# Two-layer trunk: full attention with retention, then windowed sink attention, both gated

A Trainium2 kernel in Tile, and a series of changes to it. Each change is traced through the code, then its result is given.

The kernel runs a first layer of attention heads and retention heads and a second layer of windowed attention with sinks, each followed by a gated output projection. Projections use operands split into a high and a low `float32r` part, kept per feature chunk and block group in `X`. `pipeline` walks over blocks: `front` computes the softmax tiles, `Back.T` transposes them, `Back.PV` accumulates the output one key block later, and `fill.step()` feeds projection and gate pieces into TensorE between them. Tags such as `Q`, `T`, `E`, `wg` and `wraw` share a fixed number of slots, and `ps_p` rotates over three PSUM banks. Gates and block outputs pass through DRAM tiles (`g_c`, `o_c`, `x2T_d`), so a read is correct only where its store stands earlier in program order.

## The inputs

The reference program's inputs, by name, type and shape:

~~~text
x_prompt: float32 [1, 1024, 1024]
x_sample: float32 [1, 512, 1024]
norm_g: float32 [2, 1024]
w_in_ab: float32 [1, 1024, 2816]
qk_norm_a: float32 [1, 2, 64]
ret_decay: float32 [1, 2, 4]
w_out_ab: float32 [1, 1024, 1024]
w_in_c: float32 [1, 1024, 2304]
sink_c: float32 [1, 16]
w_out_c: float32 [1, 1024, 1024]
rel_bias: float32 [32, 16]
final_norm: float32 [1024]
~~~

## The kernel

This version passes the check below. Parts that the changes do not touch are left out, as marked.

~~~python
import numpy as np
import concourse.bass as bass
import concourse.tile as tile
from concourse import mybir
from concourse.masks import make_identity
from concourse._compat import with_exitstack
F32 = mybir.dt.float32
F32R = mybir.dt.float32r
AF = mybir.ActivationFunctionType
ALU = mybir.AluOpType
AX = mybir.AxisListType
PSUM = bass.MemoryType.PSUM
DRAM = bass.MemoryType.DRAM
P = 128
D = 1024
KT = D // P
NB = 12
SEQS = ((0, 8), (8, 12))
NG = 3
GB = 4
CW = 256
ORDER = (2, 0, 1)
BLOCKS = tuple(t * GB + j for t in ORDER for j in range(GB))
PAIRS = tuple(b // 2 for b in BLOCKS[::2])
EPS = 1e-6
PRE_A = 23
POST_A = 2
LAG_B = 4
RATE_C, RATE_T = 3.40, 3.40
NEG = -1e30
@with_exitstack
def trunk_kernel(ctx, tc, x, xT, wab, woab, wc, woc, gT, qkg, ret, sink, relb, fng,
# ... lines 33 to 35 left out
    const = ctx.enter_context(tc.tile_pool(name="const", bufs=1))
    xp = ctx.enter_context(tc.tile_pool(name="xp", bufs=1))
    wp = ctx.enter_context(tc.tile_pool(name="wp", bufs=1))
    st = ctx.enter_context(tc.tile_pool(name="st", bufs=1))
    wk = ctx.enter_context(tc.tile_pool(name="wk", bufs=1))
    pp = ctx.enter_context(tc.tile_pool(name="pp", bufs=1, space=PSUM))
    dr = ctx.enter_context(tc.tile_pool(name="dr", bufs=1, space=DRAM))
    BUFS = dict(E=12, S4=3, S2=3, H=4, Q=8, T=2, O=2)
    SIZE = dict(E=512, S4=1024, S2=512, H=512, Q=512, T=512, O=512)
    def buf(tag, name, n=None, dt=F32):
        t = wk.tile([P, SIZE[tag]], dt, tag=tag, name=name, bufs=BUFS[tag])
        return t if n is None else t[:, :n]
    def ps_s(name):
        return pp.tile([P, 512], F32, tag="s", name=name, bufs=5)
    def ps_t(name):
        return pp.tile([P, 512], F32, tag="s", name=name, bufs=5)
    ring = dict(all=[0, 1, 2], fill=[0, 1, 2], out=[0, 1, 2], i=0)
    def ps_p(name, use="fill"):
        free = ring[use]
        ring["i"] = next(i % 3 for i in range(ring["i"] + 1, ring["i"] + 4) if i % 3 in free)
        return pp.tile([P, 512], F32, tag=f"pj{ring['i']}", name=name, bufs=1)
    def ps_any(name):
        return ps_p(name, "all")
    def small(name, n, bufs=2):
        return st.tile([P, n], F32, tag=name, name=name, bufs=bufs)
    order = mybir.DependencyInfo(mybir.DependencyClass.NoSync, mybir.DependencyReason.DATA)
    pace = dict(after=None, marks=[], lag=5)
    def mark(i):
        pace["marks"].append(i.ins.name)
    def paced(fn):
        m = pace["marks"]
        pace["after"] = m[-1 - pace["lag"]] if len(m) > pace["lag"] else None
        fn()
        pace["after"] = None
    def mm(ps, lhsT, rhs, start, stop):
        i = nc.tensor.matmul(ps, lhsT=lhsT, rhs=rhs, start=start, stop=stop)
        if pace["after"] is not None:
            tc.add_manual_dep(i.ins, pace["after"], order, reason="a filler keeps to its place in the pipeline")
            pace["after"] = None
        return i
    def bcast(ap, n):
        return bass.AP(ap.tensor, ap.offset, [[0, P], [1, n]])
    def rstd_of(ss, n, width, r=None):
        ms = small("ms", 8, 3)[:, :width]
        nc.vector.tensor_scalar(ms, ss, 1.0 / n, EPS, ALU.mult, ALU.add)
        if r is None:
            r = small("rstd", 8, 4)[:, :width]
        nc.gpsimd.tensor_tensor(r, ms, nhalf[:, :width], ALU.pow)
        return r
    def scale_pool(o, i, s):
        nc.gpsimd.tensor_scalar(o, i, s, 1.0, ALU.mult, ALU.mult)
    def split(hi, lo, src, scale, pool=False):
        if scale is None:
            nc.scalar.activation(hi, src, AF.Copy)
            nc.vector.tensor_tensor(lo, src, hi.bitcast(F32), ALU.subtract)
        else:
            if pool:
                scale_pool(hi, src, scale)
            else:
                nc.scalar.activation(hi, src, AF.Copy, scale=scale)
            nc.vector.scalar_tensor_tensor(lo, src, scale, hi.bitcast(F32), ALU.mult, ALU.subtract)
    X = {}
    def new_x(k, t):
        for s in "hl":
            X[s, k, t] = xp.tile([P, 512], F32R, tag=f"x{s}{k}{t}", name=f"x{s}{k}{t}")
    def split_x(src, k, t, scale, pool=False):
        new_x(k, t)
        split(X["h", k, t], X["l", k, t], src, scale, pool)
    def load_w(arr, c, tag, lo=None, hook=None, ks=range(KT), raws=None):
        ts = {}
        for i in (k // 2 for k in ks[::2]):
            if raws is None:
                raw = wp.tile([P, 2 * CW], F32, tag="wraw", name="wraw", bufs=2)
                dma(out=raw, in_=arr[c, :, 2 * i:2 * i + 2, :].rearrange("p k n -> p (k n)"))
            else:
                raw = raws[i]
            w = wp.tile([P, 2, 2 * CW], F32R, tag=tag, name=tag, bufs=4)
            nc.gpsimd.tensor_scalar(w[:, 0, :], raw, 1.0, 1.0, ALU.mult, ALU.mult)
            (lo or nc.gpsimd).tensor_tensor(w[:, 1, :], raw, w[:, 0, :].bitcast(F32), ALU.subtract)
            ts[i] = w
            if hook is not None:
                hook(i)
        def get(s, k, a=0, n=CW):
            o = (k % 2) * CW + a
            return ts[k // 2][:, s, o:o + n]
        return get
    def proj_tm_k(ps, w, b, k, ks=range(KT)):
        t, o = b // GB, (b % GB) * P
        xh, xl = X["h", k, t][:, o:o + P], X["l", k, t][:, o:o + P]
        mm(ps, xh, w(0, k), k == ks[0], False)
        mm(ps, xh, w(1, k), False, False)
        mm(ps, xl, w(0, k), False, k == ks[-1])
    def proj_tm(ps, w, b, ks=range(KT)):
        for k in ks:
            proj_tm_k(ps, w, b, k, ks)
    def proj_pair(w, b, name):
        ps = ps_any(name)
        for j in range(2):
            proj_tm(ps[:, j * CW:(j + 1) * CW], w, b + j)
        return ps
    def proj_fm_k(ps, w, a, t, k, ks=range(KT)):
        mm(ps, w(0, k, a, P), X["h", k, t], k == ks[0], False)
        mm(ps, w(0, k, a, P), X["l", k, t], False, False)
        mm(ps, w(1, k, a, P), X["h", k, t], False, k == ks[-1])
    def transpose(o, i):
        return nc.tensor.transpose(o, i, ident)
    def sumsq(src, acc):
        junk = buf("O", "junk", src.shape[-1])
        nc.scalar.activation(junk, src, AF.Square, accum_out=acc)
    def block_rstd(parts, r=None):
        ss = small("ss", 4, 4)[:, :len(parts)]
        for i, p in enumerate(parts):
            sumsq(p, ss[:, i:i + 1])
        tot = small("ssum", 1, 4)
        nc.vector.tensor_reduce(tot, ss, AX.X, ALU.add)
        return rstd_of(tot, D, 1, r)
    def to_x(blocks, t, layer):
        for k in range(KT):
            ps = ps_t("trx")
            for j in range(GB):
                transpose(ps[:, j * P:(j + 1) * P], blocks[j][k // 4][:, (k % 4) * P:(k % 4 + 1) * P])
            split_x(ps, k, t, g_sb[:, layer * KT + k:layer * KT + k + 1])
    def load_block(src, name, tag="E"):
        hs = []
        for i in range(2):
            h = buf(tag, f"{name}{i}")
            dma(out=h, in_=src[:, i * 512:(i + 1) * 512])
            hs.append(h)
        return hs
    stored, gated, owed = {}, set(), []
    def settle():
        while owed:
            owed.pop(0)()
    def gate_pieces(w, j, k, t, gd, od, scale):
        ps = ps_p("psg")
        for kk in range(KT):
            proj_fm_k(ps, w, j * P, t, kk)
            if kk == 3:
                settle()
            if kk < KT - 1:
                yield
        with tc.high_priority():
            if scale is None:
                th = z = buf("T", "th")
                src = ps
            else:
                src = z = buf("T", "gz")
                nc.vector.tensor_tensor(z, ps, scale(t), ALU.mult)
                th = buf("T", "th")
            nc.scalar.activation(th, src, AF.Tanh, scale=0.5)
            if scale is None:
                nc.vector.scalar_tensor_tensor(z, th, 1.0, src, ALU.add, ALU.mult)
            else:
                nc.gpsimd.tensor_scalar(th, th, 1.0, 1.0, ALU.add, ALU.mult)
                nc.gpsimd.tensor_tensor(z, th, z, ALU.mult)
        if stored.get((id(od), k, t)) == GB:
            o = buf("T" if scale is None else "Q", "go")
            dma(out=o, in_=od[k][t])
            gated.add((id(gd), k, t))
            def product():
                nc.gpsimd.tensor_tensor(z, z, o, ALU.mult)
                dma(out=gd[k][t], in_=z)
            owed.append(product)
        else:
            dma(out=gd[k][t], in_=z)
        yield
    def gate_stream(warr, c0, gd, od, chunks, scale=None):
        for c in chunks:
            w = load_w(warr, c0 + c, "wg")
            for t in ORDER:
                for j in range(2):
                    yield from gate_pieces(w, j, 2 * c + j, t, gd, od, scale)
        settle()
    class Fill:
        def __init__(self, gen, rate):
            self.gens, self.rate, self.acc = [gen], rate, 0.0
        def step(self):
            self.acc += self.rate
            while self.acc >= 1.0:
                self.acc -= 1.0
                paced(self.one)
        def one(self):
            while self.gens:
                try:
                    return next(self.gens[0])
                except StopIteration:
                    self.gens.pop(0)
        def rest(self):
            while self.gens:
                self.one()
    def stage(name):
        s = wp.tile([P, 2, 2 * CW], F32R, tag="wg", name=name, bufs=4)
        return s[:, 0, :].bitcast(F32), s[:, 1, :].bitcast(F32)
    def mix_fm(t, ks, od, gd):
        for k in ks:
            o, g = stage("mo")
            if (id(gd), k, t) in gated:
                dma(out=o, in_=gd[k][t])
            else:
                dma(out=o, in_=od[k][t])
                dma(out=g, in_=gd[k][t])
                nc.gpsimd.tensor_tensor(o, o, g, ALU.mult)
            split_x(o, k, t, 0.5)
            yield
    def out_proj_fm(t, warr, ks, res, dst, finish, prev, lo, keep=False):
        acc = buf("T", "acc")
        ys = []
        for c in range(4):
            w = load_w(warr, c, "w", lo, None, ks)
            for a in range(2):
                k = 2 * c + a
                y, sq = (buf("Q", "y"), stage("sq")[0]) if keep else stage("y")
                dma(out=y, in_=res(k))
                ys.append(y)
                ps = ps_p("pso")
                for kk in ks:
                    proj_fm_k(ps, w, a * P, t, kk, ks)
                    if kk != ks[-1]:
                        yield
                for side in ahead[:1] + (prev or []):
                    next(side, None)
                nc.vector.tensor_tensor(y, ps, y, ALU.add)
                if not keep:
                    dma(out=dst[k][t], in_=y)
                nc.scalar.activation(sq if k else acc, y, AF.Square)
                if k:
                    nc.gpsimd.tensor_tensor(acc, acc, sq, ALU.add)
                yield
        dg, one = stage("dg")
        nc.gpsimd.memset(one[:, :P], 1.0)
        ps = ps_s("ssq")
        for j in range(GB):
            mm(ps[:, j:j + 1], acc[:, j * P:(j + 1) * P], one[:, 0:1], True, True)
        r = rstd_of(ps[:, :GB], D, GB)
        ps = ps_s("R")
        for j in range(GB):
            nc.vector.tensor_scalar(dg[:, j * P:(j + 1) * P], ident, r[:, j:j + 1], None, ALU.mult)
            mm(ps[:, j * P:(j + 1) * P], one[:, :P], dg[:, j * P:(j + 1) * P], True, True)
        rb = buf("T", "rb")
        nc.scalar.activation(rb, ps, AF.Copy)
        yield
        def fin():
            for k in range(KT):
                y = ys[k]
                if not keep:
                    y = stage("yn")[0] if prev is None else buf("Q", "yn")
                    dma(out=y, in_=dst[k][t])
                finish(t, k, y, rb)
                yield
        if prev is None:
            late.append(fin())
        else:
            yield from fin()
    late, ahead = [], []
    def drain(gens):
        while gens:
            for _ in gens.pop():
                pass
    def out_proj(t, warr, ks, res, finish):
        def fetch(c):
            raws = {}
            for i in (k // 2 for k in ks[::2]):
                raws[i] = buf("E", "wraw")
                dma(out=raws[i], in_=warr[c, :, 2 * i:2 * i + 2, :].rearrange("p k n -> p (k n)"))
            return raws
        def convert(c, raws):
            return load_w(warr, c, "wg" if c % 2 else "w", nc.vector, None, ks, raws)
        with tc.high_priority():
            ws = [convert(0, None)]
        x1 = [load_block(res(t * GB + j), "xr") for j in range(GB)]
        raws = fetch(1)
        for c in range(4):
# ... lines 308 to 319 left out
    def scratch(name):
        return [[dr.tile([P, 512], F32, name=f"{name}{k}{t}")[:] for t in range(NG)] for k in range(KT)]
    o_ab, g_ab, o_c, g_c = scratch("oab"), scratch("gab"), scratch("oc"), scratch("gc")
    x1_d = {b: dr.tile([P, D], F32, name=f"x1d{b}")[:] for b in range(GB, 2 * GB)}
    x1T_d, x2T_d = scratch("x1T"), scratch("x2T")
    q_d = [[dr.tile([P, CW], F32, name=f"qd{g}_{b}")[:] for b in range(NB)] for g in range(2)]
    tabq_d = dr.tile([P, 1024], F32, name="tabqd")[:].rearrange("p (f b d) -> p f b d", f=2, b=8)
    brow_d = dr.tile([16, 512], F32, name="browd")[:]
    btab_d = dr.tile([16, P, 512], F32, name="btabd")[:]
    sp_d = {(n, g, i): dr.tile([P, 1024 if i == 0 else 512], F32, name=f"sp{n}{g}{i}")[:]
            for n in ("ak", "av", "ch", "cl", "cv") for g in range(2) for i in range(2)}
    ident = const.tile([P, P], F32, name="ident")
    make_identity(nc, ident)
    nhalf = const.tile([P, 8], F32, name="nhalf")
    nc.vector.memset(nhalf, -0.5)
    g_sb = const.tile([P, 3 * KT], F32, name="g_sb")
    lg = const.tile([P, 8], F32, name="lg")
    kdec = const.tile([P, 8], F32, name="kdec")
    cdec = const.tile([P, 8], F32, name="cdec")
    sink_s = const.tile([P, 16], F32, name="sink_s")
    rs = const.tile([P, NB], F32, name="rs")
    nc.vector.memset(rs, 0.0)
    def fetch_xt(t, k):
        xt = buf("Q", "xt")
        dma(out=xt, in_=xT[k][:, t * 512:(t + 1) * 512])
        return xt
    def load_xt(t, k, xt=None):
        split_x(fetch_xt(t, k) if xt is None else xt, k, t, g_sb[:, k:k + 1], t == 2)
    def block_stats(t):
        for b in range(t * GB, t * GB + GB):
            block_rstd(load_block(x[b], "xb", "H"), rs[:, b:b + 1])
# ... lines 351 to 362 left out
    def rope_table(i):
        tab = buf("S4", "tab").rearrange("p (f b d) -> p f b d", f=2, b=8)
        dma(out=tab, in_=ropeA)
        qk = buf("E", "qkg_s", 128)
        dma(out=qk, in_=bcast(qkg[i:i + 1], 128))
        if i == 0:
            nc.vector.tensor_scalar(qk, qk, 0.125, None, ALU.mult)
        for f in range(2):
            nc.vector.tensor_tensor(tab[:, f], tab[:, f], qk[:, f * 64:f * 64 + 64].unsqueeze(1)
                                    .to_broadcast([P, 8, 64]), ALU.mult)
        return tab
# ... lines 374 to 387 left out
    def seq_tiles(dt, *names):
        return [[buf("S4", n + "0", None, dt), buf("S2", n + "1", None, dt)] for n in names]
    def at(pair, b):
        return pair[0][:, b * P:(b + 1) * P] if b < 8 else pair[1][:, (b - 8) * P:(b - 7) * P]
    def group(pair, t):
        return pair[0][:, t * 512:(t + 1) * 512] if t < 2 else pair[1]
    def spill(pair, name):
        for i in range(2):
            dma(out=sp_d[name, 1, i], in_=pair[i].bitcast(F32))
    def unspill(pair, name, i):
        nc.gpsimd.dma_start(out=pair[i], in_=sp_d[name, 1, i])
# ... lines 399 to 413 left out
    def q_pieces_a(g, w, tab, filler):
        for p in PAIRS if filler else range(NB // 2):
            b = 2 * p
            ps = (ps_p if filler else ps_any)("psq")
            for j in range(2):
                for k in range(KT):
                    proj_tm_k(ps[:, j * CW:(j + 1) * CW], w, b + j, k)
                    if k % 2 and (j, k) != (1, KT - 1):
                        yield
            z, tb = stage("zq") if filler else (buf("E", "zq"), None)
            for j in range(2):
                nc.scalar.activation(z[:, j * CW:(j + 1) * CW], ps[:, j * CW:(j + 1) * CW], AF.Copy,
                                     scale=rs[:, b + j:b + j + 1])
            if filler:
                rope_norm(z.rearrange("p (b h d) -> p b h d", b=2, h=4), tb, 4, b % 8, tab)
            for j in range(2):
                dma(out=q_d[g][b + j], in_=z[:, j * CW:(j + 1) * CW])
            yield
    def q_late(p):
        z, tb = buf("E", "zq"), buf("H", "tbq")
        for j in range(2):
            dma(out=z[:, j * CW:(j + 1) * CW], in_=q_d[0][2 * p + j])
        tab = buf("Q", "tabs", 256).rearrange("p (f b d) -> p f b d", f=2, b=2)
        pos = (2 * p) % 8
        dma(out=tab, in_=tabq_d[:, :, pos:pos + 2, :])
        rope_norm(z.rearrange("p (b h d) -> p b h d", b=2, h=4), tb, 4, 0, tab)
        for j in range(2):
            dma(out=q_d[0][2 * p + j], in_=z[:, j * CW:(j + 1) * CW])
    def kv_pair(p):
        z = kv_raw[p]
        for j in range(2):
            nc.scalar.activation(z[:, j], z[:, j], AF.Copy, scale=rs[:, 2 * p + j:2 * p + j + 1])
        k = z[:, :, 0]
        rope_norm(k, buf("H", "tbk", 256), 2, (2 * p) % 8, rk)
# ... lines 448 to 495 left out
    def v4(t):
        return t.rearrange("p (b i) -> p b i", b=GB)
    def b_proj(w, b0):
        zs = []
        for j in range(0, GB, 2):
            ps = proj_pair(w, b0 + j, "psb")
            z = buf("E", "z")
            for i in range(2):
                nc.scalar.activation(z[:, i * CW:(i + 1) * CW], ps[:, i * CW:(i + 1) * CW], AF.Copy,
                                     scale=rs[:, b0 + j + i:b0 + j + i + 1])
            zs.append(z.rearrange("p (b d) -> p b d", b=2))
        return zs
    bmarks = []
    def retention(h, w, b0, b1):
        n = b1 - b0
        stt = buf("S4" if n == 8 else "S2", "stt").rearrange("p (b e) -> p b e", e=P)
# ... lines 512 to 516 left out
        for i0 in parts:
# ... lines 518 to 556 left out
            tiles.append((vs, qfb, sT))
        return lambda: retain(h, b0, n, parts, tiles, stt, kvs)
    def retain(h, b0, n, parts, tiles, stt, kvs):
        for i in range(n - 1):
            nc.vector.scalar_tensor_tensor(stt[0:64, i + 1, :], stt[0:64, i, :], cdec[0:64, h:h + 1],
                                           kvs[i // GB][0:64, i % GB, :], ALU.mult, ALU.add)
            j = n - 1 - i
            nc.vector.scalar_tensor_tensor(stt[64:128, j - 1, :], stt[64:128, j, :], cdec[64:128, 4 + h:5 + h],
                                           kvs[j // GB][64:128, j % GB, :], ALU.mult, ALU.add)
        for i0, (vs, qfb, sT) in zip(parts, tiles):
            po = ps_t("po")
            pov = v4(po)
            for j in range(GB):
                mm(pov[:, j, :], sT[:, j, :], vs[j], True, False)
                mm(pov[:, j, :], qfb[:, j, :], stt[:, i0 + j, :], False, True)
            sq = buf("O", "sq")
            nc.scalar.activation(sq, po, AF.Square)
            ss = small("ssa", 8)[:, :GB]
            nc.vector.tensor_reduce(ss, v4(sq), AX.X, ALU.add)
            r = rstd_of(ss, P, GB)
            on = v4(buf("O", "on"))
            nc.vector.tensor_tensor(on, pov, r.unsqueeze(2).to_broadcast([P, GB, P]), ALU.mult)
            pt = ps_t("pto")
            for j in range(GB):
                transpose(v4(pt)[:, j, :], on[:, j, :])
            oT = buf("H", "oT")
            nc.scalar.activation(oT, pt, AF.Copy)
            dma(out=o_ab[4 + h][(b0 + i0) // GB], in_=oT)
            stored[id(o_ab), 4 + h, (b0 + i0) // GB] = GB
    def bias_table():
        oh = buf("H", "oh")
        dma(out=oh[:32], in_=onehot)
        rb = buf("H", "rb", 16)
        dma(out=rb[:32], in_=relb)
        wm = buf("H", "wm")
        dma(out=wm[:16], in_=wmask)
        pb = ps_s("pb")
        mm(pb[:16], rb[:32], oh[:32], True, True)
        nc.vector.tensor_tensor(wm[:16], pb[:16], wm[:16], ALU.add)
        dma(out=brow_d, in_=wm[:16])
        dma(out=btab_d, in_=bass.AP(brow_d.tensor, brow_d.offset, [[512, 16], [0, P], [1, 512]]))
    tail = lambda: None
    for h in range(4):
        w = ws[h]
        if h < 3:
            ws.append(load_w(wab, h + 1, "w" if h % 2 else "wg"))
        for (b0, b1) in SEQS:
            tail, last = retention(h, w, b0, b1), tail
            last()
            if 1 <= 2 * h + (b0 > 0) <= NB // 2:
                q_late(PAIRS[2 * h + (b0 > 0) - 1])
    class Back:
        def __init__(self, eget, n, vget, od, k0, t, j, gd):
            self.n, self.eget, self.vget, self.od, self.k0, self.t, self.j = n, eget, vget, od, k0, t, j
            self.e, self.gd = {}, gd
            self.po = None
        def T(self, kb):
            pt = ps_t("pte")
            for h in range(4):
                i = transpose(pt[:, h * P:(h + 1) * P], self.eget(h, kb))
            mark(i)
            self.e[kb] = eh, el = buf("H", "eh", None, F32R), buf("H", "el", None, F32R)
            split(eh, el, pt, None)
        def PV(self, kb):
            if kb == 0:
                self.po = ps_p("po", "out")
            po = self.po
            eh, el = self.e[kb]
            mm(po, self.vget(kb), eh, kb == 0, False)
            mm(po, self.vget(kb), el, False, kb == self.n - 1)
            if kb < self.n - 1:
                return
            with tc.high_priority():
                self.evac(po)
        def evac(self, po):
            lo = buf("O", "olo")[:64].rearrange("p (h q) -> p h q", h=4)
            nc.scalar.activation(lo, po[64:128].rearrange("p (h q) -> p h q", h=4), AF.Copy)
            oT = buf("O", "oT", 256).rearrange("p (a q) -> p a q", a=2)
            pov = po[0:64].rearrange("p (a c q) -> p a c q", a=2, c=2)
            lov = lo.rearrange("p (a c) q -> p a c q", c=2)
            for c in range(2):
                nc.vector.tensor_tensor(oT[64 * c:64 * c + 64], pov[:, :, c, :], lov[:, :, c, :], ALU.add)
            if self.gd is not None:
                return self.mix(oT)
            for a in range(2):
                dma(out=self.od[self.k0 + a][self.t][:, self.j * P:(self.j + 1) * P], in_=oT[:, a, :])
                key = id(self.od), self.k0 + a, self.t
                stored[key] = stored.get(key, 0) + 1
        def mix(self, oT):
            g = buf("Q", "gq", 256) if self.od is o_ab else stage("gq")[0][:, :256]
            g = g.rearrange("p (a q) -> p a q", a=2)
            sl = slice(self.j * P, (self.j + 1) * P)
            for a in range(2):
                dma(out=g[:, a, :], in_=self.gd[self.k0 + a][self.t][:, sl])
            nc.gpsimd.tensor_tensor(oT, oT, g, ALU.mult)
            for a in range(2):
                k = self.k0 + a
                if self.j == 0:
                    new_x(k, self.t)
                split(X["h", k, self.t][:, sl], X["l", k, self.t][:, sl], oT[:, a, :], 0.5)
    def pipeline(units, prep, front, cap, frees, rate, fill, hook, before=None):
        n = len(units)
        st_ = dict(u=0, gen=None, live=0)
        ctxs, backs, pend = {0: prep(units[0])}, {}, []
        def advance():
            u = st_["u"]
            if u >= n:
                return False
            if st_["gen"] is None:
                st_["gen"] = front(units[u], ctxs.pop(u))
                if u + 1 < n:
                    ctxs[u + 1] = prep(units[u + 1])
                st_["need"] = next(st_["gen"])
            if st_["live"] + st_["need"] > cap:
                return False
            st_["live"] += st_["need"]
            try:
                st_["need"] = next(st_["gen"])
            except StopIteration as e:
                backs[u] = e.value
                st_["u"], st_["gen"] = u + 1, None
            return True
        credit = 0.0
        for u in range(n):
            while u not in backs:
                advance()
                if before is not None and backs:
                    before()
                    before = None
            back = backs.pop(u)
            for kb in range(back.n):
                back.T(kb)
                st_["live"] -= frees(kb, back.n)
                credit = min(credit + rate(back.n), 4.0)
                while credit >= 1.0 and advance():
                    credit -= 1.0
                fill.step()
                for f in pend:
                    f()
                pend = [lambda bk=back, kb=kb: bk.PV(kb)]
                if kb == 0:
                    hook(units[u])
        for f in pend:
            f()
    def prep_a(u):
        g, b = u
        qd = buf("Q", "qd")
        q4 = qd.rearrange("p (h c d) -> p h c d", h=4, c=2)
        for c in range(2):
            dma(out=q4[:, :, c, :], in_=q_d[g][b].rearrange("p (h d) -> p h d", h=4))
        pt = ps_t("ptq")
        for h in range(4):
            transpose(pt[:, h * P:(h + 1) * P], qd[:, h * P:(h + 1) * P])
        qh, ql = buf("Q", "qh", None, F32R), buf("Q", "ql", None, F32R)
        split(qh, ql, pt, None)
        return qh, ql
    R = []
    def rbuild():
        R.extend((buf("S4", "R0"), buf("S2", "R1")))
        ones = buf("H", "ones", P)
        nc.vector.memset(ones, 1.0)
        for t in range(NG):
            ps = ps_s("R")
            dg = buf("T", "dg")
            for j in range(GB):
                b = t * GB + j
                nc.vector.tensor_scalar(dg[:, j * P:(j + 1) * P], ident, rs[:, b:b + 1], None, ALU.mult)
                mm(ps[:, j * P:(j + 1) * P], ones, dg[:, j * P:(j + 1) * P], True, True)
            nc.scalar.activation(group(R, t), ps, AF.Copy)
    def fill_a():
        yield from q_pieces_a(1, load_w(wab, 6, "w"), rq1, True)
        rbuild()
        bias_table()
        yield from gate_stream(wab, 7, g_ab, o_ab, (2, 3, 1, 0), lambda t: group(R, t))
    kv_a = {}
    def load_a(name, g, b):
        i = 0 if b < 8 else 1
        if (name, g, i) not in kv_a:
            kv_a[name, g, i] = buf(("S4", "S2")[i], name, None, F32R)
            nc.gpsimd.dma_start(out=kv_a[name, g, i], in_=sp_d[name, g, i])
        return kv_a[name, g, i]
    def front_a(u, ctx):
# ... lines 739 to 743 left out
        K = load_a("ak", g, b)
# ... lines 745 to 747 left out
        for h in range(4):
            yield nh
            ss = []
            nm2 = small("nm2", 2, 4)
            for c in range(nh):
                kk = K[:, c * 512:(c + 1) * 512]
                s = ps_s("s")
                mm(s, qh[:, h * P:(h + 1) * P], kk, True, False)
                mm(s, ql[:, h * P:(h + 1) * P], kk, False, True)
                nc.vector.tensor_reduce(nm2[:, c:c + 1] if nh == 2 else nm[:, h:h + 1], s, AX.X, ALU.max, negate=True)
                ss.append(s)
# ... lines 759 to 776 left out
    def fin_fm(t, k, y, rb):
        nc.gpsimd.tensor_tensor(y, y, rb, ALU.mult)
        split_x(y, k, t, g_sb[:, KT + k:KT + k + 1])
    KS_A = (0, 1, 4, 5, 6, 7, 2, 3)
# ... lines 781 to 798 left out
    def begin():
        for _ in range(PRE_A):
            fill.one()
        tail()
        for _ in range(POST_A):
            fill.one()
# ... lines 805 to 809 left out
    def norm_ab(t, x1):
        for j, hs in enumerate(x1):
            for i in range(2):
                dma(out=x1_d[t * GB + j][:, i * 512:(i + 1) * 512], in_=hs[i])
            r = block_rstd([hs[0], hs[1][:, :CW], hs[1][:, CW:]])
            for h in hs:
                scale_pool(h, h, r)
        x1_ab.extend(x1)
# ... lines 818 to 832 left out
    for i in (1, 0):
        KH, KL, V = seq_tiles(F32R, "KH", "KL", "V")
        for t in ORDER:
            pt = ps_t("ptk")
            for j in range(GB):
# ... lines 838 to 842 left out
                nc.vector.tensor_tensor(vb[:, 64:128], vr[:, b % 2, i, :], vb[:, 0:64].bitcast(F32), ALU.subtract)
            split(group(KH, t), group(KL, t), pt, None)
        if i == 1:
            spill(KH, "ch")
            spill(KL, "cl")
            spill(V, "cv")
    def q_pieces(w, j, t, qst):
        ps = ps_p("psq")
        for k in range(KT):
            proj_fm_k(ps, w, j * P, t, k)
            if k < KT - 1:
                yield
        for e in range(2):
            r0, r1 = 64 * e, 64 - 64 * e
            q = qst[2 * j + e]
            split(q[r0:r0 + 64], q[r1:r1 + 64], ps[r0:r0 + 64], 0.125)
        yield
    k_c, v_c = {0: (KH, KL)}, {0: (V,)}
    qs = {}
    bias_c = {}
    class FillC:
        def __init__(self):
            self.gates, self.cur, self.acc, self.more = gate_stream(wc, 5, g_c, o_c, range(4)), iter(()), 0.0, []
        def fill_set(self, n):
            if n < 4 * NG:
                c, t = n // NG, ORDER[n % NG]
                if n % NG == 0:
                    self.w = load_w(wc, 1 + c, "w")
                qs[n] = [buf("Q", f"qs{h}", None, F32R) for h in range(4)]
            for j in range(2):
                if n < 4 * NG:
                    yield from q_pieces(self.w, j, t, qs[n])
                if n > 0:
                    for _ in range(9):
                        if next(self.gates, self) is not self:
                            yield
        def start(self, n):
            for _ in self.cur:
                pass
            self.cur = self.fill_set(n)
            self.rate = RATE_C if n < 11 else RATE_T
        def step(self):
            self.acc += self.rate
            while self.acc >= 1.0:
                self.acc -= 1.0
                paced(self.one)
        def one(self):
            if next(self.cur, self) is self:
                while self.more and next(self.more[0], self) is self:
                    self.more.pop(0)
        def rest(self):
            for _ in self.cur:
                pass
            while self.more:
                self.one()
    fillc = FillC()
    fillc.start(0)
    def prep_c(u):
        pass
    def load_bias(c):
        if c not in bias_c:
            bias_c[c] = [buf("E", "bias", 384) for h in range(4)]
            for h in range(4):
                dma(out=bias_c[c][h], in_=bass.AP(btab_d.tensor, btab_d.offset + (4 * c + h) * P * 512 + 127,
                                                  [[511, P], [1, 384]]))
    def load_c(c, names, out):
        if c // 2 not in out:
            out[c // 2] = seq_tiles(F32R, *names)
            for i in range(2):
                for pair, n in zip(out[c // 2], names):
                    unspill(pair, n, i)
        return out[c // 2]
    def vget_c(c, kb):
        return at(load_c(c, ("cv",), v_c)[0], kb)
    def front_c(u, ctx):
        c, b = u
        t, j = b // GB, b % GB
        if j == 0:
            fillc.start(c * NG + ORDER.index(t) + 1)
        load_bias(c)
        KH, KL = load_c(c, ("ch", "cl"), k_c)
        bias = bias_c[c]
        s0, s1 = (0, 8) if b < 8 else (8, 12)
        k0, k1 = max(b - 1, s0), min(b + 2, s1)
        nk = (k1 - k0) * P
        bo = (k0 - b + 1) * P
        mx, nm, l, se, rl = (small(n, 8 if n == "l" else 4) for n in ("mx", "nm", "l", "se", "rl"))
        yield 4
        es = [buf("E", "ec", 384) for h in range(4)]
        i = 0 if b < 8 else 1
        rr = slice((k0 - 8 * i) * P, (k1 - 8 * i) * P)
        for h in range(4):
            s = ps_s("sc")[:, :nk]
            q = qs[c * NG + ORDER.index(t)][h][:, j * P:(j + 1) * P]
            mm(s, q, KH[i][:, rr], True, False)
            mm(s, q, KL[i][:, rr], False, True)
            nc.vector.tensor_tensor_reduce(es[h][:, :nk], s, bias[h][:, bo:bo + nk], 1.0,
                                           sink_s[:, 4 * c + h:4 * c + h + 1], ALU.add, ALU.max, mx[:, h:h + 1])
            if h % 2:
                p = slice(h - 1, h + 1)
                nc.vector.tensor_scalar(nm[:, p], mx[:, p], -1.0, None, ALU.mult)
                for a in (h - 1, h):
                    nc.scalar.activation(es[a][:, :nk], es[a][:, :nk], AF.Exp, bias=nm[:, a:a + 1],
                                         accum_out=l[:, a:a + 1])
                nc.vector.tensor_tensor(se[:, p], sink_s[:, 4 * c + h - 1:4 * c + h + 1], nm[:, p], ALU.add)
                nc.scalar.activation(se[:, p], se[:, p], AF.Exp)
                nc.vector.tensor_tensor(l[:, p], l[:, p], se[:, p], ALU.add)
                nc.vector.reciprocal(rl[:, p], l[:, p])
                for a in (h - 1, h):
                    scale_pool(es[a][:, :nk], es[a][:, :nk], rl[:, a:a + 1])
            if h < 3:
                yield 0
        return Back(lambda h, kb: es[h][:, kb * P:(kb + 1) * P], k1 - k0, lambda kb: vget_c(c, k0 + kb), o_c, 2 * c, t, j,
                    g_c if (c, t) == (3, 1) else None)
    def fin_out(t, k, y, rb):
        nc.vector.scalar_tensor_tensor(y, y, g_sb[:, 2 * KT + k:2 * KT + k + 1], rb, ALU.mult, ALU.mult)
        dma(out=(out_p0, None, out_s)[t][k], in_=y)
    KS_C = tuple(range(KT))
    def hook_c(u):
        c, b = u
        if c == 3 and b in (BLOCKS[GB], BLOCKS[2 * GB]):
            t = 2 if b == BLOCKS[GB] else 0
            for _ in fillc.gates:
                pass
            if t == 2:
                late.clear()
            drain(ahead)
            drain([mix_fm(t, KS_C if t else KS_C[6:], o_c, g_c)])
            ahead.append(mix_fm(0 if t else 1, KS_C[:6], o_c, g_c))
            fillc.more.append(out_proj_fm(t, woc, KS_C, lambda k: x1T_d[k][t], x2T_d, fin_out, None if t else late, nc.vector, t == 0))
    pipeline([(c, b) for c in range(4) for b in BLOCKS], prep_c, front_c, BUFS["E"] - 4,
             lambda kb, n: 4 if kb == n - 1 else 0, lambda n: 3.5, fillc, hook_c)
    drain(ahead)
    fillc.rest()
    fn = buf("S4", "fn")
    dma(out=fn, in_=bcast(fng, D))
    def fin_c(t, x2):
        for j, hs in enumerate(x2):
            r = block_rstd([hs[0], hs[1][:, :CW], hs[1][:, CW:]])
            nc.gpsimd.tensor_tensor(hs[0], hs[0], fn[:, :512], ALU.mult)
            nc.vector.scalar_tensor_tensor(hs[1], hs[1], r, fn[:, 512:], ALU.mult, ALU.mult)
            nc.scalar.activation(hs[0], hs[0], AF.Copy, scale=r)
            for i, h in enumerate(hs):
                dma(out=out_p1[j][:, i * 512:(i + 1) * 512], in_=h)
    out_proj(1, woc, KS_C, lambda b: x1_d[b], fin_c)
def _constants():
    perm = np.concatenate([np.arange(0, 64, 2), np.arange(1, 64, 2)])
# ... lines 990 to 995 left out
    def table(a):
        a = a.astype(np.float64)
        c, s = np.cos(a), np.sin(a)
        t = np.stack([np.concatenate([c, c], 1), np.concatenate([-s, s], 1)]).astype(np.float32)
        return np.ascontiguousarray(t.reshape(2, 8, P, 64).transpose(2, 0, 1, 3))
# ... lines 1001 to 1014 left out
def _chunks(w, cols):
    w = w[:, cols] if cols is not None else w
    n = w.shape[1] // CW
    return np.ascontiguousarray(w.reshape(KT, P, n, CW).transpose(2, 1, 0, 3))
def kernel(x_prompt, x_sample, norm_g, w_in_ab, qk_norm_a, ret_decay, w_out_ab, w_in_c, sink_c, w_out_c,
# ... lines 1020 to 1022 left out
    A = np.asarray
# ... lines 1024 to 1056 left out
    for name in ["x", "xT", "wab", "woab", "wc", "woc", "gT", "qkg", "ret", "sink", "relb", "fng",
# ... lines 1058 to 1060 left out
        args.append(nc.dram_tensor(f"in_{name}", a.shape, mybir.dt.from_np(a.dtype), kind="ExternalInput").ap())
    for n, shape in (("out_p0", (KT, P, 512)), ("out_p1", (GB, P, D)), ("out_s", (KT, P, 512))):
        args.append(nc.dram_tensor(n, shape, F32, kind="ExternalOutput").ap())
# ... lines 1064 to 1070 left out
~~~

## The check

Each version is built for the chip and then run in the instruction-level simulator with its race detector on. The run must end, and the outputs must be finite and agree with the reference within bounds. A version can fail by a data race (a PSUM bank conflict among them), a semaphore race, a deadlock, NaN or inf, wrong values, a read of memory that it has not written, or a refusal by the build. The simulator fills memory that was never written with NaN and refuses most reads of bytes that still belong to an earlier tile. Tile gives a tile its slot at its first write; tiles of one tag take their slots in the order in which the code first writes them, while other ready work may be reordered; a deadlock over slots is found when the kernel is built.

## Change 1, to the kernel above

~~~diff
--- before.py
+++ after.py
@@ -189,7 +189,7 @@
                 nc.gpsimd.tensor_scalar(th, th, 1.0, 1.0, ALU.add, ALU.mult)
                 nc.gpsimd.tensor_tensor(z, th, z, ALU.mult)
         if stored.get((id(od), k, t)) == GB:
-            o = buf("T" if scale is None else "Q", "go")
+            o = wp.tile([P, 2 * CW], F32, tag="wraw", name="go", bufs=2)
             dma(out=o, in_=od[k][t])
             gated.add((id(gd), k, t))
             def product():
@@ -201,6 +201,7 @@
         yield
     def gate_stream(warr, c0, gd, od, chunks, scale=None):
         for c in chunks:
+            settle()
             w = load_w(warr, c0 + c, "wg")
             for t in ORDER:
                 for j in range(2):
@@ -229,8 +230,8 @@
     def mix_fm(t, ks, od, gd):
         for k in ks:
             o, g = stage("mo")
-            if (id(gd), k, t) in gated:
-                dma(out=o, in_=gd[k][t])
+            if gd is None or (id(gd), k, t) in gated:
+                dma(out=o, in_=(od if gd is None else gd)[k][t])
             else:
                 dma(out=o, in_=od[k][t])
                 dma(out=g, in_=gd[k][t])
@@ -611,6 +612,8 @@
             self.e, self.gd = {}, gd
             self.po = None
         def T(self, kb):
+            if kb == 1 and self.gd is not None:
+                self.load_gates()
             pt = ps_t("pte")
             for h in range(4):
                 i = transpose(pt[:, h * P:(h + 1) * P], self.eget(h, kb))
@@ -638,17 +641,26 @@
                 nc.vector.tensor_tensor(oT[64 * c:64 * c + 64], pov[:, :, c, :], lov[:, :, c, :], ALU.add)
             if self.gd is not None:
                 return self.mix(oT)
+            self.store(oT)
+        def store(self, oT):
             for a in range(2):
                 dma(out=self.od[self.k0 + a][self.t][:, self.j * P:(self.j + 1) * P], in_=oT[:, a, :])
                 key = id(self.od), self.k0 + a, self.t
                 stored[key] = stored.get(key, 0) + 1
+        def load_gates(self):
+            if self.od is o_c and (self.k0, self.t) == (6, 1):
+                g = stage("gq")[0][:, :256]
+            else:
+                g = buf("Q" if self.od is o_ab else "T", "gq", 256)
+            self.g = g.rearrange("p (a q) -> p a q", a=2)
+            for a in range(2):
+                dma(out=self.g[:, a, :], in_=self.gd[self.k0 + a][self.t][:, self.j * P:(self.j + 1) * P])
         def mix(self, oT):
-            g = buf("Q", "gq", 256) if self.od is o_ab else stage("gq")[0][:, :256]
-            g = g.rearrange("p (a q) -> p a q", a=2)
             sl = slice(self.j * P, (self.j + 1) * P)
-            for a in range(2):
-                dma(out=g[:, a, :], in_=self.gd[self.k0 + a][self.t][:, sl])
-            nc.gpsimd.tensor_tensor(oT, oT, g, ALU.mult)
+            if self.od is o_c and (self.k0, self.t) != (6, 1):
+                nc.gpsimd.tensor_tensor(oT, oT, self.g, ALU.mult)
+                return self.store(oT)
+            nc.vector.tensor_tensor(oT, oT, self.g, ALU.mult)
             for a in range(2):
                 k = self.k0 + a
                 if self.j == 0:
@@ -872,10 +884,9 @@
             for j in range(2):
                 if n < 4 * NG:
                     yield from q_pieces(self.w, j, t, qs[n])
-                if n > 0:
-                    for _ in range(9):
-                        if next(self.gates, self) is not self:
-                            yield
+                for _ in range(9):
+                    if next(self.gates, self) is not self:
+                        yield
         def start(self, n):
             for _ in self.cur:
                 pass
@@ -953,7 +964,7 @@
             if h < 3:
                 yield 0
         return Back(lambda h, kb: es[h][:, kb * P:(kb + 1) * P], k1 - k0, lambda kb: vget_c(c, k0 + kb), o_c, 2 * c, t, j,
-                    g_c if (c, t) == (3, 1) else None)
+                    g_c)
     def fin_out(t, k, y, rb):
         nc.vector.scalar_tensor_tensor(y, y, g_sb[:, 2 * KT + k:2 * KT + k + 1], rb, ALU.mult, ALU.mult)
         dma(out=(out_p0, None, out_s)[t][k], in_=y)
@@ -967,8 +978,8 @@
             if t == 2:
                 late.clear()
             drain(ahead)
-            drain([mix_fm(t, KS_C if t else KS_C[6:], o_c, g_c)])
-            ahead.append(mix_fm(0 if t else 1, KS_C[:6], o_c, g_c))
+            drain([mix_fm(t, KS_C if t else KS_C[6:], o_c, None)])
+            ahead.append(mix_fm(0 if t else 1, KS_C[:6], o_c, None))
             fillc.more.append(out_proj_fm(t, woc, KS_C, lambda k: x1T_d[k][t], x2T_d, fin_out, None if t else late, nc.vector, t == 0))
     pipeline([(c, b) for c in range(4) for b in BLOCKS], prep_c, front_c, BUFS["E"] - 4,
              lambda kb, n: 4 if kb == n - 1 else 0, lambda n: 3.5, fillc, hook_c)
~~~

The change moves `go` to tag `wraw`, advances the `g_c` stream, and has every layer-C block load its gates at `kb == 1` and multiply before storing to `o_c`, or splitting into `X` for c = 3, t = 1. Two things are to be checked: whether each `g_ab` and `g_c` tile is stored in program order before `load_gates` reads it, and whether the two `T` slots can serve `gq` alongside `th`, `acc` and `rb`.

`fill_set(n)` now calls `next(self.gates, self)` 18 times for every n, and a gate piece takes eight calls. `fillc.start` at j == 0 exhausts set n, so 18(n+1) calls precede blocks that need 16(n+1). Each `g_c` tile is stored first. `g_ab` plays no part below: its `gq` comes from `Q`.

`cap` 8 holds two blocks, so a front opens two blocks ahead, and set 4 starts at c = 0, block 6, `kb` 0, after 72 calls. The five steps of blocks 6 and 7 run 17 entries: eight of `q_pieces`, one gate piece, and the opening of piece k = 2, t = 1, which takes a bank for `psg`. `ps_p` rotates: block 7's `po`, `psq`, then block 8's `po` (c = 1) needs `psg`'s bank.

Eight `q_pieces` entries and seven gate entries later, at block 9's `kb` 2, comes `th`, behind `gq` of blocks 8 and 9, which hold both `T` slots. Block 8's `gq` waits for `mix`, hence for `po`, hence for `psg`, hence for `th`. Block 9 cannot advance: block 8's `eh` and `el` hold all four `H` slots until its `PV`. The circle is closed.

Verdict: it deadlocks.

Result: the version deadlocked.

~~~text
DeadlockException: Deadlock detected!
Tile ch0_14108 (needed by I-14112, InstDMACopy from kernel.py::399) is waiting for a slot of tag 'S4' of pool 'wk' (bufs=3); all of that tag's slots are held by KH0_11081, KL0_11083, V0_11085.
Tile po_12987 (needed by I-12988, InstMatmult from kernel.py::71) is waiting for a slot of tag 'pj2' of pool 'pp' (bufs=1); all of that tag's slots are held by psg_12884.
Tile eh_12995 (needed by I-12997, InstActivation from kernel.py::89) is waiting for a slot of tag 'H' of pool 'wk' (bufs=4); all of that tag's slots are held by eh_12896, eh_12936, el_12897, el_12937.
Tile th_13104 (needed by I-13105, InstActivation from kernel.py::185) is waiting for a slot of tag 'T' of pool 'wk' (bufs=2); all of that tag's slots are held by gq_12928, gq_13027.
[cut]
~~~

## Change 2, to the kernel above

This one passes the check and is taken as given; a later change starts from it.

~~~diff
--- before.py
+++ after.py
@@ -189,7 +189,7 @@
                 nc.gpsimd.tensor_scalar(th, th, 1.0, 1.0, ALU.add, ALU.mult)
                 nc.gpsimd.tensor_tensor(z, th, z, ALU.mult)
         if stored.get((id(od), k, t)) == GB:
-            o = buf("T" if scale is None else "Q", "go")
+            o = wp.tile([P, 2 * CW], F32, tag="wraw", name="go", bufs=2)
             dma(out=o, in_=od[k][t])
             gated.add((id(gd), k, t))
             def product():
@@ -201,6 +201,7 @@
         yield
     def gate_stream(warr, c0, gd, od, chunks, scale=None):
         for c in chunks:
+            settle()
             w = load_w(warr, c0 + c, "wg")
             for t in ORDER:
                 for j in range(2):
@@ -229,8 +230,8 @@
     def mix_fm(t, ks, od, gd):
         for k in ks:
             o, g = stage("mo")
-            if (id(gd), k, t) in gated:
-                dma(out=o, in_=gd[k][t])
+            if gd is None or (id(gd), k, t) in gated:
+                dma(out=o, in_=(od if gd is None else gd)[k][t])
             else:
                 dma(out=o, in_=od[k][t])
                 dma(out=g, in_=gd[k][t])
@@ -611,6 +612,8 @@
             self.e, self.gd = {}, gd
             self.po = None
         def T(self, kb):
+            if kb == 1 and self.gd is not None:
+                self.load_gates()
             pt = ps_t("pte")
             for h in range(4):
                 i = transpose(pt[:, h * P:(h + 1) * P], self.eget(h, kb))
@@ -638,17 +641,28 @@
                 nc.vector.tensor_tensor(oT[64 * c:64 * c + 64], pov[:, :, c, :], lov[:, :, c, :], ALU.add)
             if self.gd is not None:
                 return self.mix(oT)
+            self.store(oT)
+        def store(self, oT):
             for a in range(2):
                 dma(out=self.od[self.k0 + a][self.t][:, self.j * P:(self.j + 1) * P], in_=oT[:, a, :])
                 key = id(self.od), self.k0 + a, self.t
                 stored[key] = stored.get(key, 0) + 1
+        def load_gates(self):
+            if self.od is o_ab:
+                g = buf("Q", "gq", 256)
+                self.g = [g[:, :P], g[:, P:]]
+            else:
+                self.g = [bias_c[self.k0 // 2][2 * (self.j % 2) + a][:, 384:512] for a in range(2)]
+            for a in range(2):
+                dma(out=self.g[a], in_=self.gd[self.k0 + a][self.t][:, self.j * P:(self.j + 1) * P])
         def mix(self, oT):
-            g = buf("Q", "gq", 256) if self.od is o_ab else stage("gq")[0][:, :256]
-            g = g.rearrange("p (a q) -> p a q", a=2)
             sl = slice(self.j * P, (self.j + 1) * P)
+            if self.od is o_c and (self.k0, self.t) != (6, 1):
+                for a in range(2):
+                    nc.gpsimd.tensor_tensor(oT[:, a], oT[:, a], self.g[a], ALU.mult)
+                return self.store(oT)
             for a in range(2):
-                dma(out=g[:, a, :], in_=self.gd[self.k0 + a][self.t][:, sl])
-            nc.gpsimd.tensor_tensor(oT, oT, g, ALU.mult)
+                nc.vector.tensor_tensor(oT[:, a], oT[:, a], self.g[a], ALU.mult)
             for a in range(2):
                 k = self.k0 + a
                 if self.j == 0:
@@ -872,10 +886,9 @@
             for j in range(2):
                 if n < 4 * NG:
                     yield from q_pieces(self.w, j, t, qs[n])
-                if n > 0:
-                    for _ in range(9):
-                        if next(self.gates, self) is not self:
-                            yield
+                for _ in range(9):
+                    if next(self.gates, self) is not self:
+                        yield
         def start(self, n):
             for _ in self.cur:
                 pass
@@ -901,9 +914,9 @@
         pass
     def load_bias(c):
         if c not in bias_c:
-            bias_c[c] = [buf("E", "bias", 384) for h in range(4)]
+            bias_c[c] = [buf("E", "bias") for h in range(4)]
             for h in range(4):
-                dma(out=bias_c[c][h], in_=bass.AP(btab_d.tensor, btab_d.offset + (4 * c + h) * P * 512 + 127,
+                dma(out=bias_c[c][h][:, :384], in_=bass.AP(btab_d.tensor, btab_d.offset + (4 * c + h) * P * 512 + 127,
                                                   [[511, P], [1, 384]]))
     def load_c(c, names, out):
         if c // 2 not in out:
~~~

## Change 3, to the kernel above

~~~diff
--- before.py
+++ after.py
@@ -276,10 +276,8 @@
         yield
         def fin():
             for k in range(KT):
-                y = ys[k]
-                if not keep:
-                    y = stage("yn")[0] if prev is None else buf("Q", "yn")
-                    dma(out=y, in_=dst[k][t])
+                y = stage("yn")[0] if prev is None else buf("Q", "yn")
+                dma(out=y, in_=dst[k][t])
                 finish(t, k, y, rb)
                 yield
         if prev is None:
~~~

The change makes `fin` in `out_proj_fm` always load `y` from `dst[k][t]` into a new tile, where the `keep` case used the tiles held in `ys`. Two things are to be checked: whether `dst[k][t]` has been written before `fin` reads it in every call, including the one with `keep` true, and whether the `Q` slots can serve `yn` alongside the `y` tiles.

In `out_proj_fm` the only store to `dst` is `dma(out=dst[k][t], in_=y)`, still under `if not keep:`. `hook_c` passes `x2T_d` as `dst` and `t == 0` as `keep`. For t = 2 `keep` is false, all eight tiles `x2T_d[k][2]` are stored, and its `fin` reads written memory. For t = 0 `keep` is true: each sum stays in a `y` tile of tag `Q`, and no printed line writes `x2T_d[k][0]`. The new `fin` nevertheless issues `dma(out=y, in_=dst[k][t])` for k = 0 to 7. The first of these loads fetches `x2T_d[0][0]`, a full 128 × 512 tile that was never written and so holds NaN. `fin_out` would multiply that by `rb` and send it to `out_p0`.

The slots are no obstacle. With `ys` unread in `fin`, a `y` tile is last read by the `Square` activation, so the eight `Q` slots come free before the `yn` tiles take them in turn, each let go after its store in `fin_out`. The break is the missing store: the sums for t = 0 existed only in the tiles that `fin` no longer uses.

Verdict: it produces NaN or inf.

Result: the version produced NaN or inf.

~~~text
NonfiniteError: x2T00_199 has 65536 nan elements, 100%
~~~

## Change 4, on top of change 2

~~~diff
--- before.py
+++ after.py
@@ -201,7 +201,6 @@
         yield
     def gate_stream(warr, c0, gd, od, chunks, scale=None):
         for c in chunks:
-            settle()
             w = load_w(warr, c0 + c, "wg")
             for t in ORDER:
                 for j in range(2):
@@ -966,7 +965,7 @@
             if h < 3:
                 yield 0
         return Back(lambda h, kb: es[h][:, kb * P:(kb + 1) * P], k1 - k0, lambda kb: vget_c(c, k0 + kb), o_c, 2 * c, t, j,
-                    g_c if (c, t) == (3, 1) else None)
+                    g_c)
     def fin_out(t, k, y, rb):
         nc.vector.scalar_tensor_tensor(y, y, g_sb[:, 2 * KT + k:2 * KT + k + 1], rb, ALU.mult, ALU.mult)
         dma(out=(out_p0, None, out_s)[t][k], in_=y)
@@ -980,8 +979,8 @@
             if t == 2:
                 late.clear()
             drain(ahead)
-            drain([mix_fm(t, KS_C if t else KS_C[6:], o_c, g_c)])
-            ahead.append(mix_fm(0 if t else 1, KS_C[:6], o_c, g_c))
+            drain([mix_fm(t, KS_C if t else KS_C[6:], o_c, None)])
+            ahead.append(mix_fm(0 if t else 1, KS_C[:6], o_c, None))
             fillc.more.append(out_proj_fm(t, woc, KS_C, lambda k: x1T_d[k][t], x2T_d, fin_out, None if t else late, nc.vector, t == 0))
     pipeline([(c, b) for c in range(4) for b in BLOCKS], prep_c, front_c, BUFS["E"] - 4,
              lambda kb, n: 4 if kb == n - 1 else 0, lambda n: 3.5, fillc, hook_c)
~~~

The change drops `settle()` at the start of each gate chunk, passes `g_c` to every layer-C `Back`, and lets `mix_fm` read `o_c` alone. Two things are to be checked: whether `load_w` can obtain `wraw` slots while a `go` tile awaits its product, and whether each `o_c` tile is multiplied by its stored `g_c` gate exactly once before `mix_fm` reads it.

`owed` holds at most one `product`: a piece appends it at its end and the next piece calls `settle()` at `kk == 3`. At a chunk boundary one `go` therefore holds one of the two `wraw` slots. `load_w` passes its four raw tiles through the other slot, each leaving after the two operations that make `w`. The product itself reads only `z` and `o`, written before `load_w`, so neither waits for the other.

`fillc.start` exhausts set n before its blocks are built; 18(n+1) gate calls cover the 16(n+1) that pieces 0 to 2n+1 need. At that point `stored` is below 4, so `g_c` receives plain gates. Every block has two or three key blocks, so `T(1)` runs and `load_gates` fills columns 384:512; the scores read only 0:384. The pair of bias tiles alternates with `self.j % 2`, and block j's `mix` is emitted before block j+2 loads. `mix` multiplies `oT` once and `store` writes it; with `gd` None, `mix_fm` multiplies by no gate. Tiles k = 6, 7 of t = 1 go straight into `X`, and `mix_fm` for t = 1 stops at `KS_C[:6]`. Each tile is multiplied exactly once. Two of the four bias tiles are now held until block 7's `mix`. In `E` the next bias tiles and the next chunk's block 8 then wait at most for the transposes of blocks 6 and 7, and its block 9 for that `mix`, which waits for none of them.

Verdict: it passes the check.

Result: the version passed the check.

## Change 5, to the kernel above

~~~diff
--- before.py
+++ after.py
@@ -582,7 +582,6 @@
             oT = buf("H", "oT")
             nc.scalar.activation(oT, pt, AF.Copy)
             dma(out=o_ab[4 + h][(b0 + i0) // GB], in_=oT)
-            stored[id(o_ab), 4 + h, (b0 + i0) // GB] = GB
     def bias_table():
         oh = buf("H", "oh")
         dma(out=oh[:32], in_=onehot)
@@ -640,11 +639,8 @@
                 return self.mix(oT)
             for a in range(2):
                 dma(out=self.od[self.k0 + a][self.t][:, self.j * P:(self.j + 1) * P], in_=oT[:, a, :])
-                key = id(self.od), self.k0 + a, self.t
-                stored[key] = stored.get(key, 0) + 1
         def mix(self, oT):
-            g = buf("Q", "gq", 256) if self.od is o_ab else stage("gq")[0][:, :256]
-            g = g.rearrange("p (a q) -> p a q", a=2)
+            g = buf("Q", "gq", 256).rearrange("p (a q) -> p a q", a=2)
             sl = slice(self.j * P, (self.j + 1) * P)
             for a in range(2):
                 dma(out=g[:, a, :], in_=self.gd[self.k0 + a][self.t][:, sl])
~~~

The change removes both updates of `stored`, so gates are always written to `gd` unmultiplied, and `Back.mix` always takes `gq` from tag `Q`. Two things are to be checked: whether the eight `Q` slots can serve `gq` alongside `qs` and the `y` tiles that `keep` holds until `fin`, and whether `mix_fm` multiplies every ungated `od` tile by a gate already stored.

For c == 3, t = 1, `qs` holds four `Q` slots, and `keep` makes `out_proj_fm` for t = 0 hold eight `y` tiles until `fin`. From the hook at block 0 to the pipeline's end there are 1 + 9 + 9 + 2 = 21 steps, at 3.40 at most 72 entries. The t = 2 projection, queued first, takes 8 × 8 + 1 = 65. At most seven remain, and eight belong to one k, so only the first `y` can stand among the four `gq`: 4 + 1 + 1 slots of 8. `fillc.rest()` loads the other seven after the last `gq`, when `qs` is finished, and all eight `y` fit.

With `stored` empty, `gated` stays empty and `mix_fm` always multiplies. In layer C the block-0 hook first runs `for _ in fillc.gates: pass`, and `pipeline` runs the pending `PV` before the hook, so `o_c` and `g_c` of that group are stored. In layer A a formerly gated tile had its four `o_ab` blocks stored before the gate piece; the `g_ab` store now falls in that piece rather than later in `settle()`. Each reader finds both.

Verdict: it passes the check.

Result: the version passed the check.

## Change 6, on top of change 4

~~~diff
--- before.py
+++ after.py
@@ -201,6 +201,7 @@
         yield
     def gate_stream(warr, c0, gd, od, chunks, scale=None):
         for c in chunks:
+            settle()
             w = load_w(warr, c0 + c, "wg")
             for t in ORDER:
                 for j in range(2):
@@ -611,8 +612,6 @@
             self.e, self.gd = {}, gd
             self.po = None
         def T(self, kb):
-            if kb == 1 and self.gd is not None:
-                self.load_gates()
             pt = ps_t("pte")
             for h in range(4):
                 i = transpose(pt[:, h * P:(h + 1) * P], self.eget(h, kb))
@@ -640,28 +639,14 @@
                 nc.vector.tensor_tensor(oT[64 * c:64 * c + 64], pov[:, :, c, :], lov[:, :, c, :], ALU.add)
             if self.gd is not None:
                 return self.mix(oT)
-            self.store(oT)
-        def store(self, oT):
             for a in range(2):
                 dma(out=self.od[self.k0 + a][self.t][:, self.j * P:(self.j + 1) * P], in_=oT[:, a, :])
-                key = id(self.od), self.k0 + a, self.t
-                stored[key] = stored.get(key, 0) + 1
-        def load_gates(self):
-            if self.od is o_ab:
-                g = buf("Q", "gq", 256)
-                self.g = [g[:, :P], g[:, P:]]
-            else:
-                self.g = [bias_c[self.k0 // 2][2 * (self.j % 2) + a][:, 384:512] for a in range(2)]
+        def mix(self, oT):
+            g = buf("Q", "gq", 256).rearrange("p (a q) -> p a q", a=2)
+            sl = slice(self.j * P, (self.j + 1) * P)
             for a in range(2):
-                dma(out=self.g[a], in_=self.gd[self.k0 + a][self.t][:, self.j * P:(self.j + 1) * P])
-        def mix(self, oT):
-            sl = slice(self.j * P, (self.j + 1) * P)
-            if self.od is o_c and (self.k0, self.t) != (6, 1):
-                for a in range(2):
-                    nc.gpsimd.tensor_tensor(oT[:, a], oT[:, a], self.g[a], ALU.mult)
-                return self.store(oT)
-            for a in range(2):
-                nc.vector.tensor_tensor(oT[:, a], oT[:, a], self.g[a], ALU.mult)
+                dma(out=g[:, a, :], in_=self.gd[self.k0 + a][self.t][:, sl])
+            nc.gpsimd.tensor_tensor(oT, oT, g, ALU.mult)
             for a in range(2):
                 k = self.k0 + a
                 if self.j == 0:
~~~

The change restores `settle()` per chunk, removes `load_gates` and `store` with its `stored` update, and has `mix` load `gq` from `Q` and split into `X` for every block with `gd`. Two things are to be checked: whether every `o_c` tile that `mix_fm` reads has been written, and whether `new_x` in `mix` replaces an `X` entry only after its last use as layer-C input.

`front_c` gives every layer-C `Back` the tile list `g_c`, and `evac` then does `return self.mix(oT)` before the loop that writes `self.od`. No layer-C block writes `o_c`, so the `mix_fm` calls at c == 3 would load unwritten tiles. That fault lies three chunks later than the next one.

`mix` calls `new_x(k, self.t)` at j == 0 and writes 128 of 512 columns per block, already at c = 0, while the gate pieces of chunks 1 to 3 still need `X` as input. For t = 2 and t = 0 all four slices are in place before chunk 1 reads them: wrong values, but written ones. Set 4 starts at block 6, `kb` 0, after 72 gate calls, nine pieces. The five steps of blocks 6 and 7 at 3.40 run 17 entries: eight of `q_pieces`, one piece, and the opening of piece k = 2, t = 1, whose first matmul reads all of `X["h", 0, 1]`. Blocks 4, 5 and 6 have written their slices; block 7's `evac` is emitted only at the next block's `kb` 0. Columns 384:512 still belong to the earlier tile of tag `xh01`, and that read is refused.

Verdict: it reads memory that it has not written, or goes out of bounds.

Result: the version read memory that it had not written, or went out of bounds.

~~~text
RuntimeError: Attempt to read data for sbuf tensor xh01_12604 (id: 1970) accessed memory that's potentially conflicting with
  - xh01_10843 (line 100, id: 1688)
~~~
